# A change to a kernel

A Trainium2 kernel in Tile. Each change is traced through the code before it is run; then its result is given, and at the end why.

## The inputs

From the reference program:

~~~python
D_MODEL = 2048
BATCH = 1
SEQ = 256
DEPTH = 1
GRID_W = 64
CTX_LEN = 256
NORM_EPS = 1e-6
RW_HEADS = 16
RW_HEAD_DIM = 64
RW_WIDTH = RW_HEADS * RW_HEAD_DIM
RW_DECAY_RANK = 96
RW_ICLR_RANK = 96
RW_GATE_RANK = 64
RW_GN_EPS = 64e-5
RW_COLS = 3 * RW_WIDTH + 2 * RW_DECAY_RANK + 2 * RW_ICLR_RANK + RW_GATE_RANK
RW_SPLITS = (RW_WIDTH, 2 * RW_WIDTH, 3 * RW_WIDTH, 3 * RW_WIDTH + 2 * RW_DECAY_RANK,
             3 * RW_WIDTH + 2 * RW_DECAY_RANK + 2 * RW_ICLR_RANK)
GDN_HEADS = 8
GDN_HEAD_DIM = 128
GDN_WIDTH = GDN_HEADS * GDN_HEAD_DIM
GDN_CONV = 5
GDN_CHUNK = 64
GDN_CONV_COLS = 3 * GDN_WIDTH
GDN_AB_COLS = 4 * GDN_HEADS
GATE_COLS = 2 * D_MODEL
IN_SPLITS = (RW_COLS, RW_COLS + GDN_CONV_COLS, RW_COLS + GDN_CONV_COLS + GDN_WIDTH,
             RW_COLS + GDN_CONV_COLS + GDN_WIDTH + GDN_AB_COLS)
N_IN = IN_SPLITS[-1] + GATE_COLS
FFN_HIDDEN = -(-8 * D_MODEL // (3 * 256)) * 256
HEAD_DIM = 64
GROUP_HEADS = 8
GROUP_WIDTH = GROUP_HEADS * HEAD_DIM
def setup_inputs(seed=0):
    out = dict(first_inputs(seed))
    for name, value in second_inputs(seed + 1).items():
        if name != "x":
            out[name + "_2"] = value
    return out
def setup_inputs(seed=0):
    import zlib
    import numpy as np
    out = dict(_drawn_inputs(seed))
    spreads = {}
    factors = {'rw_w2': 7.681,
     'rw_k_k': 3.855,
     'rw_k_a': 2.811,
     'rw_ln_w': 4.012,
     'rw_ln_b': 28.598,
     'gdn_norm_w': 3.425,
     'mla_q_norm_2': 3.514,
     'swa_sinks_2': 6.815}
    for name, (base, spread) in spreads.items():
        noise = np.random.default_rng([zlib.crc32(name.encode()), seed]).standard_normal(out[name].shape)
        drawn = base * np.exp(spread * noise) if base else spread * noise
        out[name] = jnp.asarray(drawn.astype(out[name].dtype))
    for name, factor in factors.items():
        out[name] = (out[name] * factor).astype(out[name].dtype)
    return out
~~~

## The kernel

This version passes the check below. Parts that the changes do not touch are left out, as marked.

~~~python
import math
from contextlib import ExitStack
import numpy as np
import concourse.bass as bass
from concourse import mybir
F32 = mybir.dt.float32
F32R = mybir.dt.float32r
AF = mybir.ActivationFunctionType
ALU = mybir.AluOpType
AX = mybir.AxisListType
PSUM = bass.MemoryType.PSUM
DRAM = bass.MemoryType.DRAM
D = 2048
T = 256
EPS = 1e-6
# ... lines 16 to 40 left out
    half = p // 64
# ... lines 42 to 59 left out
    half = p // 64
# ... lines 61 to 67 left out
    same = half[:, None] == half[None, :]
# ... lines 69 to 77 left out
    sm = np.ones((128, 8, 64))
# ... lines 79 to 84 left out
    half = p // 64
    same = half[:, None] == half[None, :]
# ... lines 87 to 102 left out
    oh = (np.arange(32)[:, None] == bucket[None, :]).astype(np.float32)
    c.add("onehot", oh)
    nm = np.zeros((16, 511))
# ... lines 106 to 139 left out
CB = constants_b()
# ... lines 141 to 143 left out
def pack(i):
# ... lines 145 to 220 left out
    of = np.cumsum([0, 384, 128, 32, 512, 512, 512, 8, 512, 128, 128, 128, 128, 128, 128, 24, 512, 128, 128])
# ... lines 222 to 249 left out
    o["wup2"] = blk(g["w_up_2"][0])
    wd2 = g["w_down_2"][0]
    o["wdn2"] = np.ascontiguousarray(np.stack([blk(wd2[:4096]), blk(wd2[4096:])], 0))
    VEC.clear()
    VEC.update(v.pos)
# ... lines 255 to 263 stand in the diff
RINGS = dict(kv=3, r=2, b2=12, b1=3, k2=25, k1=7, s2=2, s1=3, sh=4)
class Body:
    def __init__(self, ctx, tc, a, out, dbg=None):
        self.ctx, self.tc, self.nc, self.a, self.out, self.dbg = ctx, tc, tc.nc, a, out, dbg or {}
        self.nid, self.banks = 0, None
        self.cst = ctx.enter_context(tc.tile_pool(name="cst", bufs=1))
        self.psum(g=3, m=2, s=2, y=1)
        self.dr = ctx.enter_context(tc.tile_pool(name="dr", bufs=1, space=DRAM))
    def psum(self, **banks):
        if self.banks is not None:
            self.banks.close()
        self.banks = self.ctx.enter_context(ExitStack())
        for t, n in banks.items():
            setattr(self, "p" + t, self.banks.enter_context(self.tc.tile_pool(name=self.nm("p" + t), bufs=n, space=PSUM)))
    def nm(self, s):
        self.nid += 1
        return f"{s}_{self.nid}"
# ... lines 281 to 283 left out
    def C(self, name, rows=128):
        if name in C1.pos:
            lo, hi = C1.pos[name]
            return self.c1[:rows, lo:hi]
        lo, hi = CB.pos[name]
        return self.cb[:rows, lo:hi]
    def V(self, name, i=None):
        lo, hi = VEC[name]
        return self.vec[:, lo:hi] if i is None else self.vec[:, lo + i : lo + i + 1]
    def gbank(self):
        return self.pg.tile([128, 512], F32, tag="g", name=self.nm("g"))
    def mbank(self):
        return self.pm.tile([128, 512], F32, tag="m", name=self.nm("m"))
    def sbank(self):
        return self.ps.tile([128, 512], F32, tag="s", name=self.nm("s"))
# ... lines 299 to 303 left out
    def pieces(self, wap, nk):
        kp = self.kp
        for k0 in range(0, nk, kp):
            n = min(kp, nk - k0)
            raw = self.st.tile([128, kp, 128], F32, tag="raw", name=self.nm("raw"), bufs=self.nraw)
            hi = self.st.tile([128, kp, 128], F32R, tag="wh", name=self.nm("wh"), bufs=self.nhi)
            lo = self.st.tile([128, kp, 128], F32R, tag="wl", name=self.nm("wl"), bufs=self.nhi)
# ... lines 311 to 321 left out
        def alloc(self, shape, n="t"):
            return self.bp.tile(shape, F32, tag=tag, name=self.nm(n), bufs=RINGS[tag])
        return alloc
    kv = ring("kv")
# ... lines 326 to 329 left out
    def gemm(self, wap, nk, segs, kofs=0, start=True, stop=True):
        for _ in self.gemm_steps(wap, nk, segs, kofs, start, stop):
            pass
    def fill(self, n):
        for _ in range(n):
            next(self.filler, None)
    def gemm_steps(self, wap, nk, segs, kofs=0, start=True, stop=True):
        mm = self.nc.tensor.matmul
        for k0, n, hi, lo in self.pieces(wap, nk):
            for k in range(n):
                for out, xh, xl, fb in segs:
# ... lines 341 to 345 left out
                    mm(out, hi[:, k, :], xl[:, kk, :], start=False, stop=sp, skip_group_check=True)
            yield
    def setup(self):
        nc, a = self.nc, self.a
        self.vec = self.cst.tile([128, a["vec"].shape[1]], F32, name="vec")
        self.c1 = self.cst.tile([128, a["c1"].shape[1]], F32, name="c1")
        nc.sync.dma_start(self.vec, a["vec"])
        cs = self.cst.tile([128, 32], F32, name="cs")
        th = self.cst.tile([128, 32], F32, name="cth")
        lo, _ = VEC["c"]
        cv = self.vec[:, lo : lo + 32]
        nc.scalar.activation(th, cv, AF.Tanh, scale=0.5)
# ... lines 358 to 370 stand in the diff
        self.coef = self.cst.tile([128, 7, n], F32, name="coef")
        nc.vector.tensor_scalar(self.coef[:, 0], mu, -1.0, 1.0, op0=ALU.mult, op1=ALU.add)
        for q, nme in enumerate(("c0", "c1", "c2", "c3", "even", "odd")):
            nc.vector.tensor_scalar_mul(self.coef[:, 1 + q], mu, self.C(nme))
        vh = self.cst.tile([128, 32], F32, name="vh")
        lo, _ = VEC["w0"]
        nc.vector.tensor_scalar_mul(vh, self.vec[:, lo : lo + 32], -1.0)
        self.w0n, self.a0n = vh[:, 0:16], vh[:, 16:32]
        ka = self.cst.tile([128, 3, 8], F32, name="ka")
        nc.vector.tensor_copy(ka[:, 0], self.V("k_a"))
# ... lines 381 to 388 stand in the diff
            for ss in range(2):
                w = self.a["wada1"][2 * j + ss]
                pt = self.sbank()
# ... lines 392 to 404 stand in the diff
                for q in range(4):
                    mm(pc[:, 2 * q : 2 * q + 2], row[:, q * 128 : q * 128 + 128], self.C("sel", 4),
                       start=q == 0, stop=q == 3, skip_group_check=True)
                lo_, _ = VEC["b_ada"]
                b0 = lo_ + (16 if ss == 0 else 0) + 4 * j
                dst = self.mod1[:, ss, 4 * j : 4 * j + 4, :]
                nc.vector.tensor_tensor(
                    dst, pc[:, 0:8].rearrange("p (q u) -> p q u", u=2),
                    self.vec[:, b0 : b0 + 4].unsqueeze(2).to_broadcast([128, 4, 2]), op=ALU.add)
                if ss == 0:
# ... lines 415 to 421 stand in the diff
            acc = self.cst.tile([128, 512], F32, tag="acc", name=self.nm("acc"), bufs=1)
            k = 0
            while k < 16:
                n = min(self.kp // 4, 16 - k)
                raw = self.st.tile([128, self.kp, 128], F32, tag="raw", name=self.nm("ada"), bufs=self.nraw)
                raw = raw[:, 0 : 4 * n].rearrange("p (n a) b -> p n (a b)", n=n)
                nc.sync.dma_start(raw, self.a["wada2"][q, :, k : k + n, :])
                for u in range(n):
                    sc = self.silc[:, k : k + 1]
                    if k == 0:
                        nc.vector.tensor_scalar_mul(acc, raw[:, u], sc)
# ... lines 433 to 436 left out
                if k == 16:
                    pc = self.mbank()
                    for u in range(4):
                        mm(pc[:, u : u + 1], acc[:, u * 128 : u * 128 + 128], self.C("one"), start=u == 0, stop=u == 3,
                           skip_group_check=True)
# ... lines 442 to 457 left out
    def rsqrt(self, pool, out, src, scale, eps, extra=0.0):
        self.nc.scalar.activation(out, src, AF.Ln, bias=eps, scale=scale)
        self.nc.scalar.activation(out, out, AF.Exp, bias=extra, scale=-0.5)
    def logistic(self, out, src, bias=0.0):
        act = self.nc.scalar.activation
        act(out, src, AF.Exp, bias=bias, scale=-1.0)
        act(out, out, AF.Ln, bias=self.C("one"))
        act(out, out, AF.Exp, scale=-1.0)
    def phase_a(self):
# ... lines 467 to 497 stand in the diff
        co = lambda r: self.coef[:, r, ci : ci + 1]
        n = T if lat_only else 2 * T
        nc.scalar.activation(xs[:, :n], p[:, :n], AF.Copy, scale=co(0))
        xg = xs[:, 0:T].rearrange("p (r w) -> p r w", w=64)
        pg = p[:, 0:T].rearrange("p (r w) -> p r w", w=64)
        def add(o, i, r):
            nc.vector.scalar_tensor_tensor(o, i, co(r), o, op0=ALU.mult, op1=ALU.add)
# ... lines 505 to 511 left out
    def tri_inverse(self, nt, TT):
        nc, mm = self.nc, self.nc.tensor.matmul
# ... lines 514 to 524 left out
        nc.vector.transpose(
            nl.rearrange("p a (m u) -> p a m u", u=2),
            nb.rearrange("p m x -> p x m").unsqueeze(3).to_broadcast([128, 32, 16, 2]))
        tl = self.b2([128, 32, 16], "tl")
        tmp = self.b2([128, 32, 16], "tlt")
        u = self.C("unit")
        nc.vector.tensor_copy(tl, bass.AP(u.tensor, u.offset + 30, [u.ap[0], [1, 32], [-2, 16]]))
        for j in range(31):
            n, r = j // 2 + 1, 31 - j
            nc.vector.tensor_mul(
# ... lines 535 to 542 stand in the diff
        pp = self.sbank().rearrange("p (m c) -> p m c", c=32)
        for m in range(16):
            d, c = divmod(m, 8)
            for h in range(2):
                q0, q1 = slice(64 * h, 64 * h + 32), slice(64 * h + 32, 64 * h + 64)
                n = nt(d, h)
                if d == 0:
                    mm(pp[q1, m, :], n[q0, c, 32:64], v2[q0, m, :], start=True, stop=True, skip_group_check=True)
                else:
                    mm(pp[q0, m, :], n[q1, c, 0:32], v1[q1, m, :], start=True, stop=True, skip_group_check=True)
# ... lines 553 to 576 left out
        for i, pt in enumerate(low):
# ... lines 578 to 592 left out
        nc, mm = self.nc, self.nc.tensor.matmul
# ... lines 594 to 602 left out
        pt = self.mbank()
# ... lines 604 to 606 left out
    def rwkv_prep(self, s):
        nc, mm, C = self.nc, self.nc.tensor.matmul, self.C
# ... lines 609 to 622 left out
        pt = self.mbank().rearrange("p (c v) -> p c v", v=64)
# ... lines 624 to 630 left out
        sq = self.b2([128, 512], "sq")
        nc.scalar.activation(sq, k, AF.Square, scale=self.V("k_k", s))
        pt = self.mbank()
# ... lines 634 to 642 left out
        def direction(d):
            tw = self.rwkv_low(s, d, lw, gate)
            yield
            cs = self.b2([128, 512], "cs")
# ... lines 647 to 677 left out
            for h in range(2):
                i = slice(64 * h, 64 * h + 64)
                pt = self.mbank().rearrange("p (g c t) -> p g c t", g=2, c=4)
                for c in range(4):
                    mm(pt[:, :, c, :], bk[i, c, h : h + 2, :], krd[i, c, :, :], start=c == 0, stop=c == 3,
                       skip_group_check=True)
                nc.vector.tensor_mul(gk[h][:, 0:4, :], pt[:, 0], ms.to_broadcast([128, 4, 64]))
                nc.vector.tensor_mul(gr[:, h], pt[:, 1], mi.to_broadcast([128, 4, 64]))
            for h in range(2):
                i = slice(64 * h, 64 * h + 64)
                pt = self.mbank()[:, 0:256].rearrange("p (c t) -> p c t", c=4)
                for c in range(4):
                    mm(pt[:, c, :], bk[i, 4 + c, h : h + 2, :], kcd[i, c, :], start=c == 0, stop=c == 3,
                       skip_group_check=True)
# ... lines 692 to 695 left out
            for h in range(2):
                i, n = slice(64 * h, 64 * h + 64), slice(64 - 64 * h, 128 - 64 * h)
                for c in range(8):
                    mm(pt[i, self.step(c, d), :], gk[h][n, c, :], stk[h][n, c, :], start=True, stop=True,
                       skip_group_check=True)
# ... lines 701 to 703 left out
            for h in range(2):
                i = slice(64 * h, 64 * h + 64)
                pt = self.mbank().rearrange("p (c t) -> p c t", t=64)
# ... lines 707 to 714 left out
                nc.gpsimd.tensor_add(kds, kds, u[:, 0:T])
                nc.vector.tensor_copy(ec[:, :, 1:2], ext[:, ::-1, 0:1])
# ... lines 717 to 724 stand in the diff
        pt = self.sbank()
        mm(pt[:, 0:T], C("bo"), r, start=True, stop=True)
# ... lines 727 to 733 left out
    def rwkv_scan(self, t):
        nc, mm, C = self.nc, self.nc.tensor.matmul, self.C
# ... lines 736 to 739 left out
        for st in range(8):
# ... lines 741 to 743 left out
            lo_c, up = min(cc), cc[0] < cc[1]
# ... lines 745 to 791 left out
        pt = self.sbank()
        mm(pt[:, 0:T], C("bo"), y, start=True, stop=True)
        nc.vector.scalar_tensor_tensor(y, pt[:, 0:T], -1.0 / 64, y, op0=ALU.mult, op1=ALU.add)
        sq = self.s1([128, T], "ysq")
        nc.scalar.activation(sq, y, AF.Square)
        pt = self.sbank()
# ... lines 798 to 804 left out
    def gdn_gates(self, x):
        nc, mm, C, gp = self.nc, self.nc.tensor.matmul, self.C, self.xf
# ... lines 807 to 832 left out
        for nme, dst in (("tri", self.gc), ("tail", tail)):
            pt = self.mbank()[:, 0:64].rearrange("p (b c) -> p b c", c=16)
            for d in range(2):
                m = C("tri%d" % d) if nme == "tri" else G(f"tail{d}")
                mm(pt[:, :, 8 * d : 8 * d + 8], m, self.g[:, :, 8 * d : 8 * d + 8], start=d == 0, stop=d == 1,
                   skip_group_check=True)
# ... lines 839 to 844 left out
        pt = self.mbank()[:, 0:128].rearrange("p (h b c) -> p h b c", h=2, c=16)
# ... lines 846 to 863 left out
        nc, mm, C = self.nc, self.nc.tensor.matmul, self.C
# ... lines 865 to 967 left out
    def gdn_scan(self, t):
        nc, mm, C = self.nc, self.nc.tensor.matmul, self.C
# ... lines 970 to 974 left out
        for st in range(8):
# ... lines 976 to 981 left out
            if S is not None:
                x = self.s1([128, 2, 128], "x0")
                px = self.sbank()[:, 0:256].rearrange("p (h v) -> p h v", h=2)
                for hp in range(2):
                    for d in range(2):
                        r = slice(64 * pf[d], 64 * pf[d] + 64)
                        mm(px[r, hp, :], t["kn"][hp][:, cc[d] * 64 : cc[d] * 64 + 64], S[:, hp, d, :], start=True, stop=True,
                           skip_group_check=True)
# ... lines 990 to 1006 left out
            if lat:
                vb = self.s1([128, 2, 128], "vb")
                for hp in range(2):
                    nc.scalar.activation(vb[:, hp], pu[:, hp], AF.Copy,
                                         scale=self.sc[:, 1, w_, bl, 2 * g + hp : 2 * g + hp + 1])
            if st < 7:
                S2 = self.s2([128, 2, 2, 128], "S")
                for d in range(2):
# ... lines 1015 to 1020 left out
                    else:
                        for hp in range(2):
                            col = 8 * d + 2 * g + hp
# ... lines 1024 to 1034 left out
        sq = self.s2([128, 512], "osq")
        nc.scalar.activation(sq, O, AF.Square)
        pt = self.sbank()
        mm(pt, C("ones"), sq, start=True, stop=True)
        self.rsqrt(None, sq, pt, 1.0 / 128, C("eps"))
        y = self.s2([128, 512], "o")
        nc.vector.scalar_tensor_tensor(y, O, self.V("gnw"), sq, op0=ALU.mult, op1=ALU.mult)
# ... lines 1042 to 1044 left out
    def gate_cols(self):
        for j in range(16):
            pt = self.gbank()
            for i in range(2):
                yield from self.gemm_steps(self.a["wigt"][j, i], 16, [(pt[:, i * T : i * T + T], *self.xl, i == 0)])
# ... lines 1050 to 1055 stand in the diff
            nc.vector.tensor_add(out, y, x)
        else:
            nc.vector.scalar_tensor_tensor(out, y, scale, x, op0=ALU.mult, op1=ALU.add)
        for a, w in ((acc, 1.0), (acc2, self.V("final_norm_w", j))):
            if a is None:
                continue
            sq = self.sm.tile([128, T], F32, tag="sq", name=self.nm("sq"), bufs=2)
            nc.scalar.activation(sq, out, AF.Square, scale=w)
            if j == 0:
                nc.vector.tensor_copy(a, sq)
            else:
                nc.vector.tensor_add(a, a, sq)
    def sqrt_ready(self, acc):
        t = self.sm.tile([128, 1], F32, tag="one", name=self.nm("one"), bufs=1)
        self.nc.scalar.activation(t, acc[:, 0:1], AF.Sqrt)
    def rms(self, acc, acc2=None):
        nc = self.nc
        pt = self.mbank()
        r = self.sm.tile([128, T], F32, tag="rstd", name=self.nm("rstd"), bufs=1)
        nc.tensor.matmul(pt[:, 0:T], self.C("ones"), acc, start=True, stop=True)
        if acc2 is not None:
            p2 = self.mbank()
            nc.tensor.matmul(p2[:, 0:T], self.C("ones"), acc2, start=True, stop=True)
            r1 = self.sm.tile([128, T], F32, tag="rstd1", name=self.nm("r1"), bufs=1)
            nc.scalar.activation(r1, pt[:, 0:T], AF.Identity, bias=self.C("deps"), scale=EPS)
            nc.vector.tensor_add(r1, p2[:, 0:T], r1)
            nc.scalar.activation(r, r1, AF.Sqrt, scale=1.0 / D)
            nc.vector.reciprocal(r, r)
            last = nc.scalar.activation(r1, pt[:, 0:T], AF.Sqrt, bias=self.C("eps"), scale=1.0 / D)
            with self.tc.issue_after(last.ins):
                nc.scalar.preload_act_table_set("natural_log_exp_and_others")
            nc.vector.reciprocal(r1, r1)
            return r, r1
# ... lines 1089 to 1109 stand in the diff
        ol = om.tile([128, 16, T], F32R, name="ol")
        for k in range(0, 16, 2):
            raw = self.kv([128, 2, T], "oraw")
            nc.gpsimd.dma_start(raw, self.oab[:, k : k + 2])
            nc.scalar.activation(oh[:, k : k + 2], raw, AF.Copy)
            nc.vector.tensor_sub(ol[:, k : k + 2], raw, oh[:, k : k + 2])
        return oh, ol
    def merge(self, oh, ol, mm_):
# ... lines 1118 to 1120 left out
        for j in range(16):
            gt = self.sm.tile([128, 2, T], F32, tag="gt", name=self.nm("gt"), bufs=2)
            nc.gpsimd.dma_start(gt, self.gts[:, j])
            pt = self.gbank()
            self.gemm(self.a["wm"][j][:, 0:8], 8, [(pt[:, 0:T], oh, ol, True)])
            self.gemm(self.a["wm"][j][:, 8:16], 8, [(pt[:, T:], oh, ol, False)], kofs=8)
            nc.vector.tensor_mul(gt, gt, pt.rearrange("p (i t) -> p i t", i=2))
            m = self.sm.tile([128, T], F32, tag="hn", name=self.nm("m"), bufs=3)
            nc.vector.tensor_add(m, gt[:, 0], gt[:, 1])
# ... lines 1130 to 1144 stand in the diff
                nc.vector.tensor_mul(t, t, pt[:, T:])
                nc.scalar.activation(ah[:, f, :], t, AF.Copy)
                nc.vector.tensor_sub(al[:, f, :], t, ah[:, f, :])
            self.ada_to(256)
            for j in range(16):
                pt = self.gbank()
                if half and j == 12:
# ... lines 1152 to 1165 stand in the diff
                nc.scalar.activation(ah[:, f, :], t, AF.Copy)
                nc.vector.tensor_sub(al[:, f, :], t, ah[:, f, :])
            for j in range(16):
                pt = self.gbank()
# ... lines 1170 to 1186 stand in the diff
    def col(self, i, rows=128):
# ... lines 1188 to 1196 stand in the diff
        for b in range(2):
            self.nc.tensor.transpose(pt[:, b, :], src[:, 128 * b : 128 * b + 128], self.C("ident"))
        self.nc.scalar.activation(dst, pt, AF.Copy)
    def attn_head(self, ob, h, qT, kT, v, scale, bias, rs, sink=None, fq=None, fk=None):
        nc, mm, ap = self.nc, self.nc.tensor.matmul, self.ap
        ps = self.mbank()
        e = fk is None
        mm(ps[:, 0:128], qT[:, 0:128], kT[:, 0:128], start=True, stop=e, skip_group_check=True)
        mm(ps[:, 128:384], qT[:, 128:256], kT, start=False, stop=e, skip_group_check=True)
        if fk is not None:
            sel, fc = fk
            mm(ps[:, 0:128], sel, fc[:, 0:128], start=False, stop=True, skip_group_check=True)
# ... lines 1209 to 1237 left out
    def o_half(self):
        self.oT = [self.ot.tile([128, 8, T], F32R, tag=f"oT{i}", name=self.nm("oT"), bufs=2) for i in range(2)]
# ... lines 1240 to 1254 left out
            f = self.sm.tile([128, T], F32, tag="hn", name=self.nm("gf"), bufs=3)
# ... lines 1256 to 1258 left out
    def normed(self, ob, rs, tag="og"):
        og = self.ap.tile([128, 2, 512], F32, tag=tag, name=self.nm(tag), bufs=1)
        for b in range(2):
            self.nc.vector.tensor_mul(og[:, b].rearrange("p (h v) -> p h v", v=64), ob[b],
                                      rs[:, b].unsqueeze(2).to_broadcast([128, 8, 64]))
        return og
    def sigmoid(self, out, src, scale=1.0):
        nc = self.nc
        nc.vector.tensor_scalar(out, src, -scale, 80.0, op0=ALU.mult, op1=ALU.min)
        nc.scalar.activation(out, out, AF.Exp)
        nc.vector.tensor_scalar(out, out, 1.0, None, op0=ALU.add)
        nc.vector.reciprocal(out, out)
    def mla_in(self):
        nc, mm, ap, C = self.nc, self.nc.tensor.matmul, self.ap, self.C
        def lat_norm(tag, chunks, w, dim):
            x = self.mp.tile([128, len(chunks), T], F32, name=tag)
# ... lines 1275 to 1283 stand in the diff
            for n in range(len(chunks)):
                nc.vector.scalar_tensor_tensor(x[:, n], x[:, n], self.V(w, n), r, op0=ALU.mult, op1=ALU.mult)
# ... lines 1286 to 1292 stand in the diff
        nc.vector.tensor_mul(self.kpe[p, 0], ps[0:32], cos[0:32])
        nc.vector.tensor_mul(self.kpe[p, 1], ps[p], sin[p])
# ... lines 1295 to 1297 left out
        nc.scalar.activation(x[f, 0], ps[f], AF.Identity, bias=self.V("foxb")[f])
        nc.scalar.activation(x[f, 1], x[f, 0], AF.Abs)
        nc.scalar.activation(x[f, 1], x[f, 1], AF.Exp, scale=-1.0)
        nc.scalar.activation(x[f, 1], x[f, 1], AF.Ln, bias=C("one")[f])
        nc.vector.scalar_tensor_tensor(x[f, 0], x[f, 0], 0.0, x[f, 1], op0=ALU.min, op1=ALU.subtract)
# ... lines 1303 to 1315 left out
        nc, mm, ap = self.nc, self.nc.tensor.matmul, self.ap
# ... lines 1317 to 1326 left out
            wq = self.mp.tile([128, 3, 128], F32, tag="wuq", name=self.nm("wuq"), bufs=2)
# ... lines 1328 to 1367 left out
    def kv_group(self, ki, vi, tag):
        k = self.fcopy("k" + tag, self.col(ki))
        vt = self.ap.tile([128, 2, 128], F32, tag="v" + tag, name=self.nm("v" + tag), bufs=1)
        self.tok_major(vt, self.fcopy("vf", self.col(vi), bufs=2))
        return k, vt
    def nsa(self):
        nc, mm, ap, C = self.nc, self.nc.tensor.matmul, self.ap, self.C
        pe = self.np.tile([128, 160], F32, name="cpe")
        nc.sync.dma_start(pe, self.a["cpe"])
        gl = []
# ... lines 1378 to 1384 stand in the diff
                nc.scalar.activation(kc[0:64, g], ps[r], AF.Copy)
                nc.vector.tensor_copy(kc[64:128, g, 0 : T - 1], ps[r, 1:T])
            pc = self.mbank()
            for l in range(16):
                mm(pc[0:64, 0:30].rearrange("p (g c) -> p g c", g=2), w1[:, l, :], kc[:, :, 2 * l : 2 * l + 225 : 16],
                   start=l == 0, stop=l == 15, skip_group_check=True)
            for l in range(16):
                mm(pc[0:64, 30:31], w1[:, l, :], pe[:, 16 * kv + l : 16 * kv + l + 1], start=False, stop=l == 15,
                   skip_group_check=True)
# ... lines 1394 to 1426 left out
        for b in range(2):
            for h in range(8):
                qq, r = hd(h)
                mm(pc[h // 4][:, b, h % 4, 0:15], qq[r, 128 * b : 128 * b + 128], kcm[r, h // 4, :], start=True, stop=True,
                   skip_group_check=True)
        s = self.np.tile([128, 2, 8, 16], F32, name="cs")
# ... lines 1433 to 1447 left out
        og = self.np.tile([128, 2, 512], F32, tag="on", name=self.nm("on"), bufs=1)
        gate = self.tokm[:, :, 8:32].rearrange("p b (h i) -> p b h i", i=3)
        pt = self.mbank()[:, 0:256].rearrange("p (b q) -> p b q", b=2)
# ... lines 1451 to 1469 left out
    def swa(self):
# ... lines 1471 to 1473 left out
        q = [self.fcopy(f"q{i}", self.col(29 + i), 0.125) for i in range(4)]
        ob, rs = self.obanks(), ap.tile([128, 2, 8], F32, tag="rs", name=self.nm("rs"), bufs=2)
        for h in range(8):
            r = slice(64 * (h // 4), 64 * (h // 4) + 64)
            vv = [v[:, b, 64 * (h // 4) : 64 * (h // 4) + 64] for b in range(2)]
# ... lines 1479 to 1491 stand in the diff
        self.oab = self.dr.tile([128, 16, T], F32, name="oab")
        self.gts = self.dr.tile([128, 16, 2, T], F32, name="gts")
        self.low = self.dr.tile([128, 4, 512], F32, name="low")
        self.rel = self.dr.tile([16, 128, 384], F32, name="rel")
        self.filler = self.gate_cols()
        self.nfill = 0
        self.ada, self.ada_done, self.ada_rate, self.credit = self.ada2(), 0, 0.0, 0.0
        right = ExitStack()
        st_b = right.enter_context(pool("stb", side="right"))
        self.stream(st_b, 4, NRAW, NHI)
        self.xlat = right.enter_context(pool("xlat", side="right"))
        xcs = ExitStack()
# ... lines 1504 to 1510 stand in the diff
            self.gdn_gates(x0)
# ... lines 1512 to 1515 left out
            for s in range(8):
                self.nfill = FILL[0]
                t = self.rwkv_prep(s)
                self.nfill = 0
# ... lines 1520 to 1530 left out
            oh, ol = self.o_load(om)
        stc = self.ctx.enter_context(pool("stc"))
# ... lines 1533 to 1537 left out
        self.sm = self.ctx.enter_context(pool("sm"))
# ... lines 1539 to 1541 left out
        acc = xp.tile([128, T], F32, name="ssq")
        acc2 = xp.tile([128, T], F32, name="ssq2")
        self.wfa = xp.tile([128, 16], F32, name="wfa")
        nc.vector.tensor_mul(self.wfa, self.V("final_norm_w"), self.V("norm_attn"))
        nc.sync.dma_start(x, a["xT"])
        for j in range(16):
            pt = self.gbank()
            self.gemm(a["wout"][j], 16, [(pt[:, 0:T], mh, ml, True)])
            if j % 4 == 0:
                self.ada_to(4 * j + 16)
            if j == 12:
                self.sqrt_ready(acc)
# ... lines 1554 to 1572 stand in the diff
                self.snk = self.wp.tile([128, 2, 8], F32, name="snk")
                nc.sync.dma_start(self.snk[:, 0], a["sinks"][0].partition_broadcast(128))
# ... lines 1575 to 1579 left out
                for k in range(16):
                    nc.vector.scalar_tensor_tensor(x[:, k, :], x[:, k, :], self.V("final_norm_w", k), r1, op0=ALU.mult, op1=ALU.mult)
                self.fox()
                oT = self.oT
                self.tap("oT0", self.oT[0])
                self.o_half()
                with pool("np") as self.np:
# ... lines 1587 to 1600 stand in the diff
            if k % 4 == 3:
                nc.sync.dma_start(self.out[:, k - 3 : k + 1, :], x[:, k - 3 : k + 1, :])
def kernel(**inputs):
# ... lines 1604 to 1608 left out
    aps = {n: nc.dram_tensor(f"in_{n}", v.shape, F32, kind="ExternalInput").ap() for n, v in arrays.items()}
    out = nc.dram_tensor("out_0_dram", (128, 16, T), F32, kind="ExternalOutput").ap()
    with _tile.TileContext(nc) as tc:
        with ExitStack() as ctx:
# ... lines 1613 to 1616 left out
~~~

## The check

Each version is built for the chip and then run in the instruction-level simulator with its race detector on. The run must end, and the outputs must be finite and agree with the reference within bounds. A version can fail by a data race, a semaphore race, a deadlock, NaN or inf, wrong values, a read of memory that it has not written, or a refusal by the build. The simulator fills memory that was never written with NaN and refuses most reads of bytes that still belong to an earlier tile. Tile gives a tile its slot at its first write; tiles of one tag take their slots in the order in which the code first writes them, while other ready work may be reordered; a deadlock over slots is found when the kernel is built. The race detector takes semaphore waits and drains, with what follows from them, as order. Queue order serves between TensorE's matmuls and transposes, except in the row-tile case below; on another engine it does not order a compute instruction's write after an earlier compute instruction's read, whatever the distance. It also counts as data races, when nothing orders them, two engines on one PSUM bank and 32-partition quadrant, reads included; two matmuls from different row tiles of one tiling mode into one bank and quadrant; and two Pool instructions in which different Q7 cores both read or both write the same 16 partitions, the cores being counted from each operand's start partition. A wait on an engine's compute instruction covers its earlier compute instructions. Most reads of SBUF or PSUM bytes last written under another tensor's name are refused, padding included.

## Change 1, to the kernel above

~~~diff
--- before.py
+++ after.py
@@ -255,9 +255,11 @@
     return o
 VEC = {}
 ORDER = [0, 0, 1, 0, 1, 0, 1, 0, 0, 1, 1, 1]
-FILL = (1, (0,) * 8)
+FILL = (0, (0,) * 8)
+FORD = (0, 0, 1, 1, 1, 1, 1, 1, 1, 1, 0, 0)
 ADA = (0.3, 0.35, 0.6, 0.4, 0.52, 0.38)
 ARING = (8, 4, 3)
+AFULL = (2, 5)
 PS1, PS2, PS3 = None, dict(g=3, m=3, s=2), None
 NRAW, NHI = 4, 3
 CRAW, CHI = 4, 3
@@ -358,13 +360,18 @@
         nc.vector.scalar_tensor_tensor(cs, th, 1.0, cv, op0=ALU.add, op1=ALU.mult)
         nc.vector.tensor_scalar_mul(cs, cs, 0.5)
         self.silc = cs
+        self.silk = cs.rearrange("p (u k) -> p k u", u=2)
         self.cst4 = self.cst.tile([128, 16, 4], F32R, name="cst4")
         csv = cs.rearrange("p (u k) -> p k u", u=2)
         nc.scalar.activation(self.cst4[:, :, 0:2], csv, AF.Copy)
         nc.vector.tensor_sub(self.cst4[:, :, 2:4], csv, self.cst4[:, :, 0:2])
         nc.sync.dma_start(self.c1, a["c1"])
         self.cb = self.xlat.tile([128, a["cb"].shape[1]], F32, name="cb")
-        nc.sync.dma_start(self.cb, a["cb"])
+        self.mod1 = self.cst.tile([128, 2, 16, 2], F32, name="mod1")
+        self.mod2 = self.cst.tile([128, 64], F32, name="mod2")
+    def shift_coefs(self):
+        nc = self.nc
+        nc.sync.dma_start(self.cb, self.a["cb"])
         n = 28
         lo, _ = VEC["mu_k"]
         mu = self.vec[:, lo : lo + n]
@@ -381,8 +388,6 @@
         nc.vector.tensor_scalar(ka[:, 1], self.V("k_a"), -1.0, 1.0, op0=ALU.mult, op1=ALU.add)
         nc.vector.tensor_scalar_mul(ka[:, 2], self.V("r_k"), 0.5)
         self.ka = ka
-        self.mod1 = self.cst.tile([128, 2, 16, 2], F32, name="mod1")
-        self.mod2 = self.cst.tile([128, 64], F32, name="mod2")
     def ada1(self):
         nc, mm = self.nc, self.nc.tensor.matmul
         for j in range(4):
@@ -392,13 +397,20 @@
                 for k0 in range(0, 16, 2):
                     raw = self.tmp.tile([128, 2, 512], F32, tag="araw", name=self.nm("araw"), bufs=ARING[0])
                     nc.sync.dma_start(raw, w[:, k0 : k0 + 2, :])
+                    if k0 // 2 in AFULL:
+                        for k in range(2):
+                            mm(pt[:2, :], self.silk[:, k0 + k, :], raw[:, k, :], start=False, stop=False,
+                               skip_group_check=True)
+                        continue
                     hi = self.tmp.tile([128, 2, 512], F32R, tag="awh", name=self.nm("awh"), bufs=ARING[1])
                     lo = self.tmp.tile([128, 2, 512], F32R, tag="awl", name=self.nm("awl"), bufs=ARING[2])
                     nc.scalar.activation(hi, raw, AF.Copy)
                     nc.vector.tensor_sub(lo, raw, hi)
                     for k in range(2):
-                        mm(pt[:4, :], self.cst4[:, k0 + k, :], hi[:, k, :], start=k0 + k == 0, stop=False)
-                        mm(pt[:4, :], self.cst4[:, k0 + k, :], lo[:, k, :], start=False, stop=k0 + k == 15)
+                        mm(pt[:4, :], self.cst4[:, k0 + k, :], hi[:, k, :], start=k0 + k == 0, stop=False,
+                           skip_group_check=True)
+                        mm(pt[:4, :], self.cst4[:, k0 + k, :], lo[:, k, :], start=False, stop=k0 + k == 15,
+                           skip_group_check=True)
                 row = self.tmp.tile([4, 512], F32, tag="row", name=self.nm("row"), bufs=2)
                 nc.scalar.activation(row, pt[:4, :], AF.Copy)
                 pc = self.mbank()
@@ -415,7 +427,7 @@
                     lo_, _ = VEC["norm1_w"]
                     nw = self.vec[:, lo_ + 4 * j : lo_ + 4 * j + 4].unsqueeze(2).to_broadcast([128, 4, 2])
                     nc.vector.scalar_tensor_tensor(dst, dst, 1.0, nw, op0=ALU.add, op1=ALU.mult)
-            yield j
+                yield
     def ada2(self):
         nc, mm = self.nc, self.nc.tensor.matmul
         for q in range(16):
@@ -467,31 +479,37 @@
         nc, mm = self.nc, self.nc.tensor.matmul
         self.xl = [self.xlat.tile([128, 16, T], F32R, name=f"xlat{i}") for i in range(2)]
         self.xc = [self.xctx.tile([128, 16, T], F32R, name=f"xctx{i}") for i in range(2)]
+        ada = self.ada1()
+        next(ada)
         raw = [self.tmp.tile([128, 16, T], F32, name=f"xin{i}") for i in range(2)]
-        for r, n in zip(raw, ("xT", "ctxT")):
-            nc.sync.dma_start(r, self.a[n])
         pt = self.mbank()
         for k in range(16):
             sq = self.tmp.tile([128, 512], F32, tag="sq", name=self.nm("sq"), bufs=2)
-            for i in range(2):
+            for i, n in enumerate(("xT", "ctxT")):
+                if k % 4 == 0:
+                    nc.sync.dma_start(raw[i][:, k : k + 4], self.a[n][:, k : k + 4])
                 nc.scalar.activation(sq[:, i * T : i * T + T], raw[i][:, k, :], AF.Square)
             mm(pt, self.C("ones"), sq, start=k == 0, stop=k == 15)
         rstd = self.tmp.tile([128, 512], F32, name="rstd1")
         self.rsqrt(None, rstd, pt, 1.0 / D, self.C("eps"))
         low = [self.gbank() for _ in range(3)] + [self.py.tile([128, 512], F32, tag="y", name=self.nm("g"))]
-        for j in self.ada1():
+        for j in range(4):
+            next(ada)
+            if j == 3:
+                self.shift_coefs()
             for k in range(4 * j, 4 * j + 4):
                 for i, (xh, xl) in enumerate((self.xl, self.xc)):
                     t = self.tmp.tile([128, T], F32, tag="hn", name=self.nm("hn"), bufs=3)
-                    nc.vector.tensor_mul(t, raw[i][:, k, :], rstd[:, i * T : i * T + T])
-                    nc.scalar.activation(t, t, AF.Identity, bias=self.mod1[:, 1, k, i : i + 1],
-                                         scale=self.mod1[:, 0, k, i : i + 1])
-                    nc.scalar.activation(xh[:, k, :], t, AF.Copy)
-                    nc.vector.tensor_sub(xl[:, k, :], t, xh[:, k, :])
+                    b = self.mod1[:, 1, k, i : i + 1]
+                    nc.vector.scalar_tensor_tensor(t, raw[i][:, k, :], self.mod1[:, 0, k, i : i + 1],
+                                                   rstd[:, i * T : i * T + T], op0=ALU.mult, op1=ALU.mult)
+                    nc.scalar.activation(xh[:, k, :], t, AF.Identity, bias=b)
+                    nc.vector.scalar_tensor_tensor(xl[:, k, :], t, b, xh[:, k, :], op0=ALU.add, op1=ALU.subtract)
             for i, pt in enumerate(low):
                 self.gemm(self.a["wi0"][i][:, 4 * j : 4 * j + 4], 4,
                           [(pt[:, 0:T], *self.xl, True), (pt[:, T:], *self.xc, False)], kofs=4 * j,
                           start=j == 0, stop=j == 3)
+            next(ada, None)
         return low
     def shift_mix(self, xs, p, ci, lat_only=False):
         nc = self.nc
@@ -535,8 +553,8 @@
                 tmp[:, :r, :n], nl[:, j + 1 :, j : j + 1].to_broadcast([128, r, n]),
                 tl[:, j : j + 1, :n].to_broadcast([128, r, n]))
             nc.vector.tensor_add(tl[:, j + 1 :, :n], tl[:, j + 1 :, :n], tmp[:, :r, :n])
-            if self.nfill and j % 4 == 3:
-                self.fill(self.nfill)
+            if self.nfill and j % self.nfill == self.nfill - 1:
+                self.fill(1)
         v1, v2 = nb, tmp.rearrange("p a c -> p (a c)").rearrange("p (m c) -> p m c", c=32)
         nc.vector.transpose(v2.rearrange("p m (c u) -> p c m u", u=2), tl.rearrange("p a c -> p c a"))
         nc.vector.transpose(v1, v2)
@@ -717,8 +735,9 @@
             t["kr"][d], t["kc"][d], t["GR"][d], t["bkT"][d] = krd, kcd, gr, bt
             yield
         D = [direction(d) for d in range(2)]
-        for d in ORDER:
+        for d, n in zip(ORDER, FORD):
             next(D[d])
+            self.fill(n)
         t["TT"] = TT = [self.k2([128, 8, 64], "TT") for _ in range(2)]
         self.tri_inverse(lambda d, h: GK[d][h], TT)
         nc.vector.scalar_tensor_tensor(r, r, self.ka[:, 2, s : s + 1], kds, op0=ALU.mult, op1=ALU.mult)
@@ -1050,6 +1069,12 @@
             t = self.b2([128, 2, T], "gt")
             self.logistic(t, pt.rearrange("p (i t) -> p i t", i=2))
             self.nc.gpsimd.dma_start(self.gts[:, j], t)
+    def split(self, hl, k, x, w):
+        nc = self.nc
+        nc.scalar.activation(hl[0][:, k, :], x, AF.Copy, scale=w)
+        nc.vector.scalar_tensor_tensor(hl[1][:, k, :], x, w, hl[0][:, k, :], op0=ALU.mult, op1=ALU.subtract)
+    def hl(self, name):
+        return [self.hlp.tile([128, 16, T], F32R, tag=f"hl{i}", name=self.nm(name)) for i in range(2)]
     def resid(self, y, j, scale, x, out, acc, acc2=None):
         nc = self.nc
         if scale is None:
@@ -1089,21 +1114,14 @@
         nc.scalar.activation(r, pt[:, 0:T], AF.Sqrt, bias=self.C("eps"), scale=1.0 / D)
         nc.vector.reciprocal(r, r)
         return r
-    def norm(self, pool, x, r, w, shift=None, name="h"):
+    def norm(self, hl, x, r, w, shift):
         nc = self.nc
-        hi = pool.tile([128, 16, T], F32R, name=self.nm(name + "h"))
-        lo = pool.tile([128, 16, T], F32R, name=self.nm(name + "l"))
         for k in range(16):
             t = self.sm.tile([128, T], F32, tag="hn", name=self.nm("hn"), bufs=3)
             nc.vector.scalar_tensor_tensor(t, x[:, k, :], w[:, k : k + 1], r, op0=ALU.mult, op1=ALU.mult)
-            if shift is None:
-                nc.scalar.activation(hi[:, k, :], t, AF.Copy)
-                nc.vector.tensor_sub(lo[:, k, :], t, hi[:, k, :])
-            else:
-                b = shift[:, k : k + 1]
-                nc.scalar.activation(hi[:, k, :], t, AF.Identity, bias=b)
-                nc.vector.scalar_tensor_tensor(lo[:, k, :], t, b, hi[:, k, :], op0=ALU.add, op1=ALU.subtract)
-        return hi, lo
+            b = shift[:, k : k + 1]
+            nc.scalar.activation(hl[0][:, k, :], t, AF.Identity, bias=b)
+            nc.vector.scalar_tensor_tensor(hl[1][:, k, :], t, b, hl[0][:, k, :], op0=ALU.add, op1=ALU.subtract)
     def o_load(self, om):
         nc = self.nc
         oh = om.tile([128, 16, T], F32R, name="oh")
@@ -1130,15 +1148,18 @@
             nc.scalar.activation(mh[:, j, :], m, AF.Copy)
             nc.vector.tensor_sub(ml[:, j, :], m, mh[:, j, :])
         return mh, ml
-    def ffn1(self, hh, hl, x, fp, acc, acc2):
+    def ffn1(self, h, x, fp, acc, acc2):
         nc = self.nc
+        u = None
         for half in range(2):
+            if half:
+                self.rel_rows(fp)
             ah = fp.tile([128, 22, T], F32R, tag="ah", name=self.nm("ah"), bufs=1)
             al = fp.tile([128, 22, T], F32R, tag="al", name=self.nm("al"), bufs=1)
             for f in range(22):
                 pt = self.gbank()
                 for i in range(2):
-                    self.gemm(self.a["wgu"][22 * half + f, i], 16, [(pt[:, i * T : i * T + T], hh, hl, i == 0)])
+                    self.gemm(self.a["wgu"][22 * half + f, i], 16, [(pt[:, i * T : i * T + T], *h, i == 0)])
                 t = self.sm.tile([128, T], F32, tag="hn", name=self.nm("si"), bufs=3)
                 nc.scalar.activation(t, pt[:, 0:T], AF.Tanh, scale=0.5)
                 nc.vector.scalar_tensor_tensor(t, t, 1.0, pt[:, 0:T], op0=ALU.add, op1=ALU.mult)
@@ -1152,14 +1173,18 @@
                     self.sqrt_ready(acc)
                 self.gemm(self.a["wdn"][half, j], 22, [(pt[:, 0:T], ah, al, True)])
                 self.resid(pt[:, 0:T], j, self.mod2[:, 48 + j : 49 + j], x[:, j, :], x[:, j, :], *((acc, acc2) if half else (None,)))
-    def ffn2(self, hh, hl, x, fp, acc):
+                if half:
+                    u = u or self.hl("u")
+                    self.split(u, j, x[:, j, :], self.wfa[:, j : j + 1])
+        return u
+    def ffn2(self, h, x, fp, acc, r2):
         nc = self.nc
         for half in range(2):
             ah = fp.tile([128, 32, T], F32R, tag="ah", name=self.nm("ah"), bufs=1)
             al = fp.tile([128, 32, T], F32R, tag="al", name=self.nm("al"), bufs=1)
             for f in range(32):
                 pt = self.gbank()
-                self.gemm(self.a["wup2"][32 * half + f], 16, [(pt[:, 0:T], hh, hl, True)])
+                self.gemm(self.a["wup2"][32 * half + f], 16, [(pt[:, 0:T], *h, True)])
                 t = self.sm.tile([128, T], F32, tag="hn", name=self.nm("si"), bufs=3)
                 nc.scalar.activation(t, pt[:, 0:T], AF.Relu)
                 nc.vector.tensor_mul(t, t, t)
@@ -1170,17 +1195,19 @@
                 if half and j == 12:
                     self.sqrt_ready(acc)
                 self.gemm(self.a["wdn2"][half, j], 32, [(pt[:, 0:T], ah, al, True)])
-                self.resid(pt[:, 0:T], j, None, x[:, j, :], x[:, j, :], acc if half else None)
+                t = self.sm.tile([128, T], F32, tag="hn", name=self.nm("y"), bufs=3)
+                nc.vector.tensor_mul(t, pt[:, 0:T], r2)
+                self.resid(t, j, None, x[:, j, :], x[:, j, :], acc if half else None)
     def rel_rows(self, pool):
         nc = self.nc
-        c2 = pool.tile([128, 1022], F32, name="c2r")
+        oh, e = (pool.tile([128, 512], F32, name=n) for n in ("onehot", "relrow"))
         lo, _ = C2.pos["onehot"]
-        nc.sync.dma_start(c2, self.a["c2"][:, lo : lo + 1022])
+        nc.sync.dma_start(oh[0:32, 0:511], self.a["c2"][0:32, lo : lo + 511])
+        nc.sync.dma_start(e[0:16, 0:511], self.a["c2"][0:16, lo + 511 : lo + 1022])
         pt = self.mbank()
-        nc.tensor.matmul(pt[:16, 0:511], self.V("relb")[0:32], c2[0:32, 0:511], start=True, stop=True)
-        e = pool.tile([16, 511], F32, name="relrow")
-        nc.vector.tensor_add(e, pt[:16, 0:511], c2[0:16, 511:1022])
-        nc.gpsimd.dma_start(self.rel, e[:, 0:384].unsqueeze(1).to_broadcast([16, 128, 384]))
+        nc.tensor.matmul(pt[:16, 0:511], self.V("relb")[0:32], oh[0:32, 0:511], start=True, stop=True)
+        nc.vector.tensor_add(e[0:16, 0:511], pt[:16, 0:511], e[0:16, 0:511])
+        nc.gpsimd.dma_start(self.rel, e[0:16, 0:384].unsqueeze(1).to_broadcast([16, 128, 384]))
     def D2(self, name, rows=slice(0, 128)):
         lo, hi = C2.pos[name]
         return self.c2[rows, lo - 1022 : hi - 1022]
@@ -1188,9 +1215,9 @@
         pt = self.gbank()
         self.gemm(self.a["wi2"][i], 16, [(pt[:, 0:T], *self.u, True)])
         return pt[:, 0:T]
-    def fcopy(self, tag, ps, scale=1.0, shape=None, bufs=1):
+    def fcopy(self, tag, ps, scale=1.0, bufs=1):
         t = self.ap.tile([128, T], F32, tag=tag, name=self.nm(tag), bufs=bufs)
-        self.nc.scalar.activation(t, ps, AF.Copy, scale=scale)
+        self.nc.vector.scalar_tensor_tensor(t, ps, scale, self.ur, op0=ALU.mult, op1=ALU.mult)
         return t
     def tok_major(self, dst, src):
         pt = self.mbank()[:, 0:256].rearrange("p (b f) -> p b f", b=2)
@@ -1275,9 +1302,9 @@
             pt = self.mbank()
             for n, i in enumerate(chunks):
                 ps = self.col(i)
-                nc.vector.tensor_copy(x[:, n], ps)
+                nc.vector.tensor_mul(x[:, n], ps, self.ur)
                 sq = self.sm.tile([128, T], F32, tag="sq", name=self.nm("sq"), bufs=2)
-                nc.scalar.activation(sq, ps, AF.Square)
+                nc.scalar.activation(sq, x[:, n], AF.Square)
                 mm(pt[:, 0:T], C("ones"), sq, start=n == 0, stop=n == len(chunks) - 1)
             r = self.sm.tile([128, T], F32, tag="rstd", name=self.nm("rstd"), bufs=1)
             self.rsqrt(None, r, pt[:, 0:T], 1.0 / dim, C("eps"))
@@ -1286,7 +1313,7 @@
             return x
         self.ckv = lat_norm("ckv", [0], "kvn", 128)
         self.cq = lat_norm("cq", [1, 2, 3], "qn", 384)
-        ps = self.col(4)
+        ps = self.fcopy("vf", self.col(4), bufs=2)
         cos, sin = self.D2("cos"), self.D2("sin")
         self.kpe = self.mp.tile([128, 2, T], F32, name="kpe")
         p = slice(64, 96)
@@ -1378,7 +1405,7 @@
         for kv in range(2):
             w1 = self.np.tile([128, 16, 64], F32, tag="cw1", name=self.nm("cw1"), bufs=1)
             nc.sync.dma_start(w1, self.a["cw1"][:, kv * 1024 : kv * 1024 + 1024].rearrange("p (l e) -> p l e", l=16))
-            ps = self.col(5 + kv)
+            ps = self.fcopy("vf", self.col(5 + kv), bufs=2)
             kc = self.np.tile([128, 2, T], F32, tag="kc2", name=self.nm("kc2"), bufs=1)
             for g in range(2):
                 r = slice(64 * g, 64 * g + 64)
@@ -1479,13 +1506,13 @@
             self.attn_head(ob, h, q[h % 4][r], k[r], vv, 1.0, rb[:, h], rs,
                            sink=(self.snk[:, 0, h : h + 1], self.snk[:, 1, h : h + 1]))
         self.group_out(3, self.normed(ob, rs))
-    def proj2(self, half, oT, x, acc):
+    def proj2(self, half, oT, x, acc=None, h=None):
         for j in range(16):
             pt = self.gbank()
-            if half and j == 8:
-                self.sqrt_ready(acc)
             self.gemm(self.a["wout2"][half, j], 8, [(pt[:, 0:T], *oT, True)])
             self.resid(pt[:, 0:T], j, None, x[:, j, :], x[:, j, :], acc)
+            if h is not None:
+                self.split(h, j, x[:, j, :], self.V("norm_mlp", j))
     def run(self):
         nc, tc, a = self.nc, self.tc, self.a
         pool = lambda name, bufs=1, side=None: tc.tile_pool(name=name, bufs=bufs, side=side)
@@ -1504,7 +1531,6 @@
         self.xctx = xcs.enter_context(pool("xctx", side="right"))
         self.setup()
         with pool("tmp") as self.tmp:
-            self.rel_rows(self.tmp)
             low = self.phase_a()
         with pool("xf") as self.xf, pool("bp") as self.bp:
             x0 = self.rwkv_lora(low)
@@ -1554,19 +1580,20 @@
             self.resid(pt[:, 0:T], j, self.mod2[:, j : j + 1], x[:, j, :], x[:, j, :], acc)
         right.close()
         self.tap("x1", x)
+        self.hlp = self.ctx.enter_context(pool("hl"))
         with pool("f1") as fp:
             self.ada_to(192)
             self.ada_rate = ADA[5]
-            hh, hl = self.norm(fp, x, self.rms(acc), self.mod2[:, 32:48], self.mod2[:, 16:32])
+            h = self.hl("h")
+            self.norm(h, x, self.rms(acc), self.mod2[:, 32:48], self.mod2[:, 16:32])
             if PS1:
                 self.psum(**PS1)
-            self.ffn1(hh, hl, x, fp, acc, acc2)
+            self.u = self.ffn1(h, x, fp, acc, acc2)
         self.tap("x2", x)
-        with pool("up") as up, pool("oT") as self.ot:
+        with pool("oT") as self.ot:
             if PS2:
                 self.psum(**PS2)
-            r, r1 = self.rms(acc, acc2)
-            self.u = self.norm(up, x, r, self.wfa, name="u")
+            self.ur, r1 = self.rms(acc, acc2)
             with pool("wp") as self.wp, pool("ap") as self.ap:
                 self.c2 = self.wp.tile([128, a["c2"].shape[1] - 1022], F32, name="c2")
                 nc.sync.dma_start(self.c2, a["c2"][:, 1022:])
@@ -1587,14 +1614,19 @@
                     self.nsa()
                     self.swa()
             self.tap("oT1", self.oT[0])
-            self.proj2(0, oT, x, None)
-            self.proj2(1, self.oT, x, acc)
+            self.proj2(0, oT, x)
+            h = self.hl("v")
+            self.proj2(1, self.oT, x, acc, h)
         self.tap("x3", x)
         with pool("f2") as fp:
-            hh, hl = self.norm(fp, x, self.rms(acc), self.V("norm_mlp"), name="v")
             if PS3:
                 self.psum(**PS3)
-            self.ffn2(hh, hl, x, fp, acc)
+            pt = self.mbank()
+            nc.tensor.matmul(pt[:, 0:T], self.C("ones"), acc, start=True, stop=True)
+            r2 = self.sm.tile([128, T], F32, tag="rstd1", name="r2", bufs=1)
+            nc.vector.tensor_scalar(r2, pt[:, 0:T], 1.0 / D, EPS, op0=ALU.mult, op1=ALU.add)
+            nc.vector.reciprocal(r2, r2)
+            self.ffn2(h, x, fp, acc, r2)
         r = self.rms(acc)
         for k in range(16):
             nc.vector.scalar_tensor_tensor(x[:, k, :], x[:, k, :], self.V("final2", k), r, op0=ALU.mult, op1=ALU.mult)
~~~

### Trace

**Step 1. Inventory, in diff order.**
- Constants: `FILL` becomes `(0, ...)`; `FORD` (12 entries) and `AFULL = (2, 5)` are new.
- `setup`: adds the view `silk`; the `cb` load and coefficient work move to `shift_coefs`; `mod1`/`mod2` are created earlier.
- `ada1`: fp32 matmuls on `pt[:2]` for two of eight pieces; `yield` now sits inside the `ss` loop.
- `phase_a`: the generator is stepped by hand, x loads go in four-chunk pieces, and scale, rstd and bias are applied in another order.
- `tri_inverse`, `rwkv_prep`: fills move from the j loop to the `ORDER` loop.
- `split`, `hl`: new; pool `hl`, tags `hl0`/`hl1`, 16 KiB per partition each, one buffer.
- `norm`, `ffn1`, `ffn2`: take hi/lo lists; `ffn1` writes `u`; `ffn2` multiplies by `r2`.
- `rel_rows`: moves to pool `f1`, with tiles `onehot` and `relrow`.
- `fcopy`, `lat_norm`, `mla_in`, `nsa`: multiply by `self.ur`.
- `proj2`, `run`: write `v`; `self.ur` replaces the normalised `u`; `r2` uses tag `rstd1`.

**Step 2. ada1's accumulation.** `k0 // 2 in AFULL` selects k0 = 4 and 10. The first piece, k0 = 0, issues `start=k0 + k == 0`, and the last, k0 = 14, issues the stop. `cst4` columns 0:2 hold the high part of cs, and 2:4 the remainder. Full-precision products into rows 0:2 therefore stand for both halves, if `sel` sums them as it must for the other pieces. The Trainium skill's PSUM page says a matmul without the first flag adds where the bit is set; the start has set those columns for the quadrant. Each slice of `silk` is [128, 2] fp32 and `raw` is fp32, so the dtypes agree. Nothing is lost here.

**Step 3. How often is `ada` advanced?** There are eight yields, (j, ss) from (0,0) to (3,1). The first `next(ada)` does (0,0). At j=0 the body does (0,1) and `next(ada, None)` does (1,0). At j=2 they do (2,1) and (3,0). At j=3 they do (3,1), then the generator is exhausted and the default absorbs it. Both `mod1` halves for chunks 4j to 4j+3 exist before use. The counts meet.

**Step 4. Is `cb` read before its load?** The load now comes at j == 3. Before that, `ones` and `eps` are used; `rms` uses both after `right.close()` has freed the pool holding `cb`, so they are in `c1`. `sel` is read in the first `next(ada)`; which table holds it is in left-out lines. `shift_coefs` itself loads `cb` before `self.C(nme)`, and defines `nc`, `n`, `lo` and `mu`.

**Step 5. phase_a arithmetic.** t = raw·scale·rstd, `xh` = round(t + b), `xl` = (t + b) − xh. This equals the old affine form. The piecewise DMA at k = 0, 4, 8, 12 covers all 16 chunks before each Square. PSUM: `pt` from mbank lives until `rsqrt`, while the first `pc` has already been consumed. This holds.

**Step 6. Fills.** With `nfill` 0, `if self.nfill and` short-circuits before the modulo. `zip(ORDER, FORD)` has 12 pairs, so every `next(D[d])` still runs. FORD sums to 8, and one gate column takes 2·(16/4) = 8 steps, so about one `gt` tile per s enters the 12-slot `b2` ring inside the direction work. Whether that ring tolerates it depends on lines left out; it stays a small open risk.

**Step 7. The `hl` slots.** `h` is last read by the `wgu` gemms of half 1. `u = u or self.hl("u")` is first written at half 1, j = 0, after those reads in program order, and its writers need `ah`/`al`, which come from them. `v` is first written in `proj2(1)`, after every `col`. Each successor waits only on earlier work. Space: `hl` and `f1` total 32 + 44 + 4 KiB against 32 + 64 KiB for `hl` and `f2`, the latter sum as before.

**Step 8. Deferred normalisation, values.** u = x·wfa, and each column output is multiplied by r along tokens; r is a [128, T] tile equal on all partitions. The gemm is linear, so this is right wherever `col` is followed by `ur`. In `ffn2`, relu(r·h)² = r²·relu(h)², and `r2` = 1/(mean + eps). The values agree. `fcopy` has one PSUM and one SBUF input, which VectorE allows.

**Step 9. Where does `self.ur` live, and how long?** `self.ur, r1 = self.rms(acc, acc2)`. In `rms`: `r = self.sm.tile([128, T], F32, tag="rstd", ..., bufs=1)`, and the `acc2` path returns `r, r1`. So `ur` owns the single `rstd` slot of pool `sm`. Formerly r was consumed by `norm` at once; now every `fcopy` through `nsa` and `swa` reads it.

Does anything else write tag `rstd` in that span? `lat_norm` does: `r = self.sm.tile([128, T], F32, tag="rstd", name=self.nm("rstd"), bufs=1)`, followed by `self.rsqrt(None, r, pt[:, 0:T], ...)`. It is the same pool, tag and count.

First trip, `ckv`, chunks [0]: x[:,0] = ps·ur, then Square, matmul, and the Ln of `rsqrt` as the first write of r. That write needs the slot of `ur`, which is released after all its accessors. Those include `cq` (columns 1 to 3), `self.fcopy("vf", self.col(4), ...)`, `nsa`'s columns 5 and 6, and `swa`'s `q0` to `q3`.

**Step 10. Could the scheduler run all those readers first?** Columns 1 to 3 need only `u` and `gbank`, so reordering could do them. The later ones cannot all go ahead. `ckv` and `cq` each leave `pt` in an mbank that only the blocked `rsqrt` reads; `PS2` gives m=3. Tiles of one tag are first written in code order, and MLA's attention heads call `self.mbank()` in `attn_head`, with operands resting on the blocked `ckv`/`cq`; their banks cannot be written, so mbanks behind them cannot either. `kv_group` runs `fcopy("vf", ..., bufs=2)` into `tok_major`, which needs an mbank. Two `vf` tiles then stay unread, and the next `vf`, itself a reader of `ur`, has no slot. The circle is: r waits for `ur`'s readers, those wait for `vf` slots, those wait for mbanks, and those wait for r. MLA's call site is left out, but `group_out(3, ...)` in `swa` comes last and `mla_in` must precede its heads.

**Step 11. Remaining places.** `r2` takes tag `rstd1`, whose previous tile `r1` was consumed by the x rescale before `fox`. `rel_rows` loads 32 and 16 rows and reads just those, and writes `rel` before `swa` reads it. `kpe` multiplies `ps[0:32]` by `cos[0:32]` and `ps[p]` by `sin[p]`, so each pair starts in one quadrant. No further fault.

**Step 12. Weighing.** The cycle over the one-buffer `rstd` slot holds on every schedule and is met while the build places tiles, before any simulation. The `b2` ring and the home of `sel` are only possible faults. The forecast is a deadlock found at the build.

Verdict before the run: it deadlocks (chance of passing: 4 in 100).

### Result

The version deadlocked.

~~~text
DeadlockException: Deadlock detected!
Tile wuq_4492_29569 (needed by I-29570, InstDMACopy from kernel.py::1355) is waiting for a slot of tag 'wuq' of pool 'mp' (bufs=2); all of that tag's slots are held by wuq_4472_29497, wuq_4482_29533.
Tile rstd_4428_29186 (needed by I-29187, InstActivation from kernel.py::471) is waiting for a slot of tag 'rstd' of pool 'sm' (bufs=1); all of that tag's slots are held by rstd_4416_29093.
Tile vf_4653_30542 (needed by I-30543, InstTensorScalarPtr from kernel.py::1220) is waiting for a slot of tag 'vf' of pool 'ap' (bufs=2); all of that tag's slots are held by vf_4635_30408, vf_4644_30475.
Tile g_4735_30966 (needed by I-30973, InstMatmult from kernel.py::346) is waiting for a slot of tag 'g' of pool 'pg_4412' (bufs=3); all of that tag's slots are held by g_4646_30481, g_4655_30548, g_4722_30851.
Tile wh_4754_31126 (needed by I-31129, InstActivation from kernel.py::314) is waiting for a slot of tag 'wh' of pool 'stc' (bufs=3); all of that tag's slots are held by wh_4737_30968, wh_4740_30998, wh_4751_31096.
Tile raw_4771_31256 (needed by I-31259, InstDMACopy from kernel.py::313) is waiting for a slot of tag 'raw' of pool 'stc' (bufs=4); all of that tag's slots are held by raw_4753_31125, raw_4759_31159, raw_4762_31189, raw_4768_31226.
If the tiles on a line above must be live at the same time, raise bufs= for their tag or give some of them another tag.
  line 1643, in kernel: with _tile.TileContext(nc) as tc:
~~~

## Trying a fix

Steps 9 and 10 found it. `rstd_4428_29186` is the `rsqrt` output of `lat_norm`; the holder `rstd_4416_29093` is `self.ur` in the one-buffer tag of `sm`. The waits for `vf_4653_30542`, `wuq_4492_29569`, `g_4735_30966`, `wh_4754_31126` and `raw_4771_31256` queue behind it.

~~~diff
--- before.py
+++ after.py
@@ -1594,5 +1594,7 @@
             if PS2:
                 self.psum(**PS2)
-            self.ur, r1 = self.rms(acc, acc2)
+            r, r1 = self.rms(acc, acc2)
+            self.ur = self.ot.tile([128, T], F32, name="ur")
+            nc.vector.tensor_copy(self.ur, r)
             with pool("wp") as self.wp, pool("ap") as self.ap:
                 self.c2 = self.wp.tile([128, a["c2"].shape[1] - 1022], F32, name="c2")
~~~

The copy is the only reader of the `rstd` tile, so `lat_norm` gets its slot at once, and `self.ur` stays in pool `oT` until after `swa`. Values are unchanged. The added 1 KiB per partition exists only while `oT` is open, whereas a new tag in `sm` would also weigh on other phases. The open risks are the space total with `wp`, `ap` and the inner pools, and a fault hidden by the deadlock, such as the `b2` ring or PSUM banks. Chance of passing: 80 in 100.

The patched version passed the check.

The run confirms that moving `self.ur` out of the shared tag cures the fault; it was not run on a chip. The patch adds one copy and 1 KiB per partition while `oT` is open, and gives up no part of the change. The space risk did not show. "The copy is the only reader of the `rstd` tile" is false: `nc.vector.reciprocal(r, r)` in `rms` reads it first.

## Why change 1 failed

The rule comes from the check and the build's message: a tile waits until its tag has a free slot, a slot is freed only after its tile's last use, and tiles of one tag are first written in code order. When no other slot is free, a reader that depends on a later tile's write, through data or through the slots of other tags, therefore closes a circle.

In the earlier passing kernel `rms` and `lat_norm` shared the tag too, but `norm` consumed r before `mla_in`.

On a chip. The build stops while the instructions are being ordered, so no program exists and nothing reaches a chip.

The trace in hindsight. The forecast was right. Step 9 decided it: one `rstd` slot, with `ur` alive across `lat_norm`'s write.

Step 10's "need only `u` and `gbank`" is false: a column also streams through `raw`, `wh` and `wl`, and its reader multiplies by `ur`. Step 10 also picks `kv_group` for the stuck `vf`, which is a guess. The names 4635, 4644 and 4653 lie 9 apart, too close for `kv_group`'s two columns per `vf`, so the place is likely in left-out lines. The link through mbanks is no more than likely either, since the message prints no `m` line.

Steps 4 and 6 left the home of `sel` and the `b2` ring open; the patched version passed with both unchanged, which settles them for this check.

To carry over. When a change keeps a tile alive past the point where it used to be consumed, list every other write to its tag and pool, and, where the tag has no slot to spare, check whether any of its new readers depends on one of those writes, through data or through the slots of other tags.
